# A change to a kernel

A Trainium2 kernel in raw Bass. Each change is traced through the code before it is run; then its result is given, and at the end why.

## The inputs

From the reference program:

~~~python
D_MODEL = 1024
BATCH = 1
SEQ = 1024
DEPTH = 1
GRID_W = 64
D_CONV = 512
CONV_WIDTH = 31
N_HEADS = 8
HEAD_DIM = 64
D_ATTN = N_HEADS * HEAD_DIM
WIN_H_MAX = 8
WIN_W = 16
N_EXPERTS = 64
TOP_K = 8
N_GROUPS = 8
TOPK_GROUPS = 4
D_EXPERT = 256
D_SHARED = 256
ROUTE_SCALE = 2.5
DISPATCH_BLOCK = 128
EPS = 1e-6
SPLITS = (D_CONV, 2 * D_CONV, 2 * D_CONV + D_ATTN, 2 * D_CONV + 2 * D_ATTN,
          2 * D_CONV + 3 * D_ATTN, 2 * D_CONV + 3 * D_ATTN + D_MODEL)
D_IN = 2 * D_CONV + 3 * D_ATTN + 2 * D_MODEL
kernel_name = 'hybrid_conformer_natten_moe_block'
_drawn_inputs = setup_inputs
def setup_inputs(seed: int = 0) -> dict:
    key = jax.random.key(seed)
    ks = jax.random.split(key, 24)
    L = DEPTH
    f32 = jnp.float32
    def nrm(k, shape, scale):
        return jax.random.normal(k, shape, f32) * scale
    return {
        'x': nrm(ks[0], (BATCH, SEQ, D_MODEL), 1.0),
        'norm_mix_g': 1.0 + nrm(ks[1], (L, D_MODEL), 0.02),
        'w_in': nrm(ks[2], (L, D_MODEL, D_IN), D_MODEL ** -0.5),
        'q_norm_g': 1.0 + nrm(ks[3], (L, HEAD_DIM), 0.02),
        'k_norm_g': 1.0 + nrm(ks[4], (L, HEAD_DIM), 0.02),
        'rpb': nrm(ks[5], (L, N_HEADS, 2 * WIN_H_MAX - 1, 2 * WIN_W - 1), 0.5),
        'conv_dw_w': nrm(ks[6], (L, CONV_WIDTH, 1, D_CONV), CONV_WIDTH ** -0.5),
        'conv_dw_b': nrm(ks[7], (L, D_CONV), 0.02),
        'conv_ln_g': 1.0 + nrm(ks[8], (L, D_CONV), 0.02),
        'conv_ln_b': nrm(ks[9], (L, D_CONV), 0.02),
        'w_conv_out': nrm(ks[10], (L, D_CONV, D_MODEL), D_CONV ** -0.5),
        'w_attn_out': nrm(ks[11], (L, D_ATTN, D_MODEL), D_ATTN ** -0.5),
        'w_o': nrm(ks[12], (L, D_MODEL, D_MODEL), D_MODEL ** -0.5),
        'norm_ffn_g': 1.0 + nrm(ks[13], (L, D_MODEL), 0.02),
        'w_router': nrm(ks[14], (L, D_MODEL, N_EXPERTS), D_MODEL ** -0.5),
        'router_bias': nrm(ks[15], (L, N_EXPERTS), 0.01),
        'w_exp_gate': nrm(ks[16], (L, N_EXPERTS, D_MODEL, D_EXPERT), D_MODEL ** -0.5),
        'w_exp_up': nrm(ks[17], (L, N_EXPERTS, D_MODEL, D_EXPERT), D_MODEL ** -0.5),
        'w_exp_down': nrm(ks[18], (L, N_EXPERTS, D_EXPERT, D_MODEL), D_EXPERT ** -0.5),
        'w_sh_gate': nrm(ks[19], (L, D_MODEL, D_SHARED), D_MODEL ** -0.5),
        'w_sh_up': nrm(ks[20], (L, D_MODEL, D_SHARED), D_MODEL ** -0.5),
        'w_sh_down': nrm(ks[21], (L, D_SHARED, D_MODEL), D_SHARED ** -0.5),
    }
def setup_inputs(seed=0):
    import zlib
    import numpy as np
    out = dict(_drawn_inputs(seed))
    spreads = {}
    factors = {'q_norm_g': 2.783, 'k_norm_g': 2.877}
    for name, (base, spread) in spreads.items():
        noise = np.random.default_rng([zlib.crc32(name.encode()), seed]).standard_normal(out[name].shape)
        drawn = base * np.exp(spread * noise) if base else spread * noise
        out[name] = __import__('jax').numpy.asarray(drawn.astype(out[name].dtype))
    for name, factor in factors.items():
        out[name] = (out[name] * factor).astype(out[name].dtype)
    return out
~~~

## The kernel

This version passes the check below. Parts that the changes do not touch are left out, as marked.

~~~python
from contextlib import ExitStack, nullcontext
import numpy as np
import concourse.bass as bass
from concourse import mybir
P = 128
T = 1024
D = 1024
NT = T // P
KD = D // P
D_CONV = 512
NC = D_CONV // P
TAPS = 31
PAD = TAPS // 2
CPAD = T + 2 * PAD
HEADS = 8
HD = 64
D_ATTN = HEADS * HD
PAIRS = HEADS // 2
GRID_W = 64
ROWS = T // GRID_W
WIN_H = 8
WIN_W = 16
WKEYS = WIN_H * GRID_W
RELH = 2 * WIN_H - 1
RELW = 2 * WIN_W - 1
RPB_PAD = 64
EXP = 64
GROUPS = 8
PER_GROUP = EXP // GROUPS
TOP_K = 8
F = 256
KF = F // P
WEXP = (2 * KD * F) + KF * D
MAXBLK = T * TOP_K // P + EXP
NBUF = 4
ROUTE_SCALE = 2.5
EPS = 1e-6
BIG = 65536.0
NEG = -1e30
ALU = mybir.AluOpType
ACT = mybir.ActivationFunctionType
F32 = mybir.dt.float32
I32 = mybir.dt.int32
BF16 = mybir.dt.bfloat16
SLOTC = 6
AX = mybir.AxisListType.X
C_ID, C_TRI, C_ONE, C_IOTA, C_MASK, C_ROW, C_EPS, C_PID, C_EMPTY, C_BASE = 0, 128, 256, 384, 512, 576, 584, 585, 586, 587
C_END = C_BASE + MAXBLK + 4
S_DW, S_DB, S_LG, S_LB, S_QG, S_KG, S_END = 0, NC * TAPS, NC * TAPS + 4, NC * TAPS + 8, NC * TAPS + 12, NC * TAPS + 13, NC * TAPS + 14
def build(nc, x, w_in, w_conv_out, w_attn_out, w_o, w_router, w_gate, w_up, w_down,
          w_sh_gate, w_sh_up, w_sh_down, mix_g, ffn_g, router_bias, rpb_rev, small, consts, out):
    with ExitStack() as ctx:
        def sb(name, cols, dt=F32):
            return ctx.enter_context(nc.sbuf_tensor(name, [P, cols], dt))
        def sem(name):
            return ctx.enter_context(nc.semaphore(name))
        h2_rows = nc.dram_tensor("h2_rows", [T, D], F32).ap()
        arena = sb("arena", 24704)
        qT = arena[:, 0:4096].rearrange("p (a t) -> p a t", a=PAIRS)
        kT = arena[:, 4096:8192].rearrange("p (a t) -> p a t", a=PAIRS)
        x_first = arena[:, 0:8192].rearrange("p (t d) -> p t d", t=NT)
# ... lines 62 to 66 left out
        conv_u = arena[:, 20608:24704].rearrange("p (c t) -> p c t", c=NC)
        rpb_raw = arena[:, 20608:20608 + PAIRS * RELH * GRID_W]
        h2T = arena[:, 16384:24576].rearrange("p (k t) -> p k t", k=KD)
        hx = sb("hx", 8192)
        hT = hx[:, :].rearrange("p (k t) -> p k t", k=KD)
        x2 = hx[:, :].rearrange("p (t d) -> p t d", t=NT)
        bias_t = sb("bias_t", PAIRS * RELH * GRID_W)
        biasT = bias_t[:, :].rearrange("p (a r c) -> p a r c", a=PAIRS, r=RELH)
        slot_key = bias_t[:, 0:512]
# ... lines 76 to 78 left out
        end_i = bias_t[:, 1352:1416].bitcast(I32)
# ... lines 80 to 84 left out
        hsT2 = [bias_t[:, 2048 + F * i:2048 + F * (i + 1)] for i in range(2)]
        silu2 = [bias_t[:, 2560 + F * i:2560 + F * (i + 1)] for i in range(2)]
        rt = bias_t[:, 3072:3328]
        wring = sb("wring", 8192)
        wchunk = [wring[:, 4096 * i:4096 * (i + 1)] for i in range(2)]
        onehot = [bias_t[:, o:o + NT * P // 2].bitcast(BF16).rearrange("p (t j) -> p t j", t=NT) for o in (512, 3328)]
        y_sb = [wring[:, 2048 + 1024 * i:2048 + 1024 * (i + 1)] for i in range(2)]
        wr_sb = wring[:, 4096 + 2048:4096 + 2048 + 512].rearrange("p (k e) -> p k e", k=KD)
        wshd_sb = wring[:, 4096:4096 + 2048].rearrange("p (k n) -> p k n", k=KF)
        wshgu_sb = wring[:, 0:4096].rearrange("p (g k f) -> p g k f", g=2, k=KD)
        xr_t = sb("xr_t", 2048)
        hr_t = sb("hr_t", 2048)
        xr = [xr_t[:, D * i:D * (i + 1)] for i in range(2)]
        hr = [hr_t[:, D * i:D * (i + 1)] for i in range(2)]
# ... lines 99 to 113 left out
        ps = [ctx.enter_context(nc.psum_tensor(f"ps{i}", [P, 512], F32)) for i in range(8)]
        s = {n: sem(n) for n in """const_in small_in row_in rpb_in x_in0 x_in1 x0_in x1_in x2_in x3_in x4_in x5_in x6_in x7_in w_in0 w_in1 wo_in vo_in misc_in
# ... lines 116 to 121 left out
            xo_done x2_ready h2_out h2_T h2T_evA h2T_evD r_done scores_ready
            sh_done shs_ready shh_ready shT_done shT_ev shd_done acc_ready
            rt_step sel_ready sum_ready cum_done blk_done tab_ready
            oh_step oh_ready idx_done idx_step xg_in0 xg_in1 xT_done xT_evA xT_evD gu_done silu_ready hs_ready
            hsT_done hsT_ev y_done y_evA y_evD y_out to_ready wl0 wl1 w_ready acc_out row_parts weight_ready weight_parts""".split()}
        def gchunk(slot, part, m):
            c = wchunk[slot]
            c = c[:, 0:2 * KD * P].rearrange("p (k n) -> p k n", k=KD) if part == "gate" else c[:, 2 * KD * P:2 * (KD + NC) * P].rearrange("p (k n) -> p k n", k=NC)
            return c[:, :, P * (m % 2):P * (m % 2) + P]
# ... lines 131 to 138 left out
        NPLAIN = len(plain)
        wload = [0, 0]
        chunk_at = []
        for i in range(NPLAIN + KD):
# ... lines 143 to 145 left out
            chunk_at.append((slot, wload[slot]))
        def chunk_used(eng, i):
            if i < NPLAIN:
                name, n = (("ag_done", NC), ("ag_done", 2 * NC), ("qk_done", NT), ("qk_done", 2 * NT), ("v_done", NT))[i]
            else:
                name, n = "m_done", 4 * (i - NPLAIN + 1)
            eng.wait_ge(s[name], n)
        def chunk_here(eng, i):
            eng.wait_ge(s[f"w_in{chunk_at[i][0]}"], chunk_at[i][1])
        def arena_w(e4, part):
            base = e4 * WEXP
            if part == "gu":
                return arena[:, bass.ds(base, 2 * KD * F)].rearrange("p (g k f) -> p g k f", g=2, k=KD)
            return arena[:, bass.ds(base + 2 * KD * F, KF * D)].rearrange("p (k n) -> p k n", k=KF)
        AG_STEPS = [(0, 0), (1, 0), (0, 1), (1, 1), (2, 0), (2, 1), (3, 0), (3, 1)]
        LN_STEP = 10
        scores = [rt[:, EXP * i:EXP * (i + 1)] for i in range(2)]
# ... lines 163 to 184 left out
        def load_plain(sp, i):
            slot = chunk_at[i][0]
            c = wchunk[slot].rearrange("p (k n) -> p k n", k=KD)
            at = 0
            for c0, n in plain[i]:
                sp.dma_start(c[:, :, at:at + n], w_in_k[:, :, c0:c0 + n]).then_inc(s[f"w_in{slot}"], 16)
                at += n
        def load_gates(sp, g):
            i = NPLAIN + g
            chunk_used(sp, i - 2)
            slot = chunk_at[i][0]
            c = wchunk[slot]
            c0 = 2 * P * (g % 4)
            gate0, w_k = ((GB0, ao_k), (GA0, co_k))[g // 4]
            sp.dma_start(c[:, 0:2 * KD * P].rearrange("p (k n) -> p k n", k=KD), w_in_k[:, :, gate0 + c0:gate0 + c0 + 2 * P]).then_inc(s[f"w_in{slot}"], 16)
            sp.dma_start(c[:, 2 * KD * P:2 * (KD + NC) * P].rearrange("p (k n) -> p k n", k=NC), w_k[:, :, c0:c0 + 2 * P]).then_inc(s[f"w_in{slot}"], 16)
        def load_expert(sp, e, buf, par):
            gu = arena_w(buf, "gu")
            for g, w in ((0, w_gate), (1, w_up)):
                sp.dma_start(gu[:, g].rearrange("p k f -> p (k f)"), w[bass.ds(e, 1)].rearrange("e (p k) f -> p (e k f)", k=KD)
                             ).then_inc(s[f"wl{par}"], 16)
            sp.dma_start(arena_w(buf, "dn").rearrange("p k n -> p (k n)"), w_down[bass.ds(e, 1)].rearrange("e (p k) n -> p (e k n)", k=KF)
                         ).then_inc(s[f"wl{par}"], 16)
        def expert_here(sp, e, par):
            if isinstance(e, int):
                v = 48 * (e // 2 + 1)
            else:
                v = 24 * e + (48 if par == 0 else 24)
            sp.wait_ge(s[f"wl{par}"], v)
            sp.sem_inc(s["w_ready"], 1)
        def query_block(pool, r, a):
            for hh in range(2):
                pr = slice(64 * hh, 64 * hh + 64)
                pool.tensor_copy(qblk[a % 2][pr, 64 * hh:64 * hh + 64], qT[pr, a, bass.ds(r * GRID_W, GRID_W)]
                                 ).then_inc(s["qblk_ready"], 1)
        def gather(pool, b, u, last_token):
            if isinstance(b, int):
                pool.wait_ge(s["idx_step"], 3 * b + 3)
                if b >= 2:
                    pool.wait_ge(s["xT_done"], b - 1)
            else:
                steps, turned = pool.to_reg(3 * b + 3), pool.to_reg(b - 1)
                pool.wait_ge(s["h2_out"], 16 * NT)
                pool.wait_ge(s["idx_step"], steps)
                pool.wait_ge(s["xT_done"], turned)
            pool.indirect_dma_start(hr[u % 2], None, h2_rows, bass.IndirectOffsetOnAxis(ap=idx_i[:, u:u + 1], axis=0),
                                    bounds_check=last_token, oob_is_err=False).then_inc(s[f"xg_in{u % 2}"], 16)
        def expert_of(eng, b):
            return eng.value_load(blk_i[0:1, bass.ds(b, 1)], min_val=0, max_val=EXP - 1)
        def window(r):
            if isinstance(r, int):
                return min(max(r - WIN_H // 2, 0), ROWS - WIN_H)
            first = (r > WIN_H // 2) * (r - WIN_H // 2) - (r > ROWS - WIN_H // 2) * (r - (ROWS - WIN_H // 2))
            return first.with_bounds(min_val=0, max_val=ROWS - WIN_H)
        def value_tile(r0):
            return (r0 % 2) * NT + r0 // 2
        def key_start(pe, r):
            return window(r) * GRID_W if isinstance(r, int) else pe.snap(window(r) * GRID_W)
        def value_start(pe, r):
            if isinstance(r, int):
                return value_tile(window(r)) * D_ATTN
            return pe.snap(value_tile(pe.snap(window(r))) * D_ATTN)
        def all_rows(eng, row):
            row(0, first=True)
            with eng.Fori(0, (ROWS - 2) // 2) as q:
                row(q * 2 + 1)
                row(q * 2 + 2)
            row(ROWS - 1, last=True)
        def score(pe, it, a, k0):
            pe.wait_ge(s["qblk_ready"], 2 * it + 2)
            mm = pe.matmul(ps[a][:, :], qblk[a % 2][:, :], kT[:, a, bass.ds(k0, WKEYS)], start=True, stop=True)
            mm.then_inc(s["s_done"], 1)
        def turn_p(pe, it, a):
            pe.wait_ge(s["p_ready"], it + 3)
            pe.wait_ge(s["pT_ev"], it + 1)
            for j in range(4):
                mm = pe.transpose(ps[4 + a % 2][:, P * j:P * j + P], half[4 + a % 2][:, P * j:P * j + P], ident)
            mm.then_inc(s["pT_done"], 1)
        def values(pe, it, a, v0):
            pe.wait_ge(s["pT_ev"], it + 3)
            pe.wait_ge(s["o_ev"], it + 4)
            for j in range(4):
                mm = pe.matmul(ps[6][:, 0:P], half[6 + a % 2][:, P * j:P * j + P],
                               arena[:, bass.ds(v0 + (8192 + j * D_ATTN + a * P), P)], start=(j == 0), stop=(j == 3))
            mm.then_inc(s["o_done"], 1)
        def turn_o(pe, it, a):
            pe.wait_ge(s["o_ev"], it + 5)
            pe.wait_ge(s["oT_ev"], 2 * it + 2)
            pe.transpose(ps[7][:, 0:P], osb[a % 2][:, :], ident).then_inc(s["oT_done"], 1)
        def slots(pe, b, par, e):
            pe.wait_ge(s["oh_ready"], b + 1)
            if not (isinstance(b, int) and b == 0):
                pe.wait_ge(s["idx_step"], 3 * b)
            for t in range(NT):
                mm = pe.matmul(ps[6][:, 256:256 + SLOTC], onehot[par][:, t, :], slot_tab[:, bass.ds(SLOTC * e + SLOTC * EXP * t, SLOTC)],
                               start=(t == 0), stop=(t == NT - 1))
            mm.then_inc(s["idx_done"], 1)
        def turn_x(pe, b, par):
            pe.wait_ge(s[f"xg_in{par}"], 8 * b + (16 if par == 0 else 8))
            if not (isinstance(b, int) and b == 0):
                pe.wait_ge(s["xT_evA"], b)
                pe.wait_ge(s["xT_evD"], b)
            for k in range(KD):
                mm = pe.transpose(ps[k // 4][:, P * (k % 4):P * (k % 4) + P], hr[par][:, k * P:(k + 1) * P], ident)
            mm.then_inc(s["xT_done"], 1)
        def gate_up(pe, b, par, e):
            pe.wait_ge(s["w_ready"], e + 1)
            pe.wait_ge(s["xT_evA"], b + 1)
            pe.wait_ge(s["xT_evD"], b + 1)
            if not (isinstance(b, int) and b == 0):
                pe.wait_ge(s["hs_ready"], b)
            for k in range(KD):
                mm = pe.matmul(ps[2 + par][:, :], xr[par][:, k * P:(k + 1) * P], gu_cols(e, k), start=(k == 0), stop=(k == KD - 1))
            mm.then_inc(s["gu_done"], 1)
        def turn_h(pe, b, par):
            pe.wait_ge(s["hs_ready"], b + 2)
            pe.wait_ge(s["hsT_ev"], b + 1)
            for k in range(KF):
                mm = pe.transpose(ps[7][:, P * k:P * k + P], hs2[par][:, P * k:P * k + P], ident)
            mm.then_inc(s["hsT_done"], 1)
        def down(pe, b, par, e):
            pe.wait_ge(s["hsT_ev"], b + 2)
            pe.wait_ge(s["y_evA"], b + 1)
            pe.wait_ge(s["y_evD"], b + 1)
            for n in range(2):
                for k in range(KF):
                    mm = pe.matmul(ps[4 + n][:, :], hsT2[par][:, P * k:P * k + P], dn_cols(e, k, n), start=(k == 0), stop=(k == KF - 1))
            mm.then_inc(s["y_done"], 1)
        def gu_cols(e, k):
            buf = (e % NBUF) * WEXP
            return arena[:, bass.ds(buf + k * F, KD * F + F)].rearrange("p (a f) -> p a f", f=F)[:, ::KD, :]
        def dn_cols(e, k, n):
            return arena[:, bass.ds((e % NBUF) * WEXP + (2 * KD * F + k * D + 512 * n), 512)]
        def rms_act(act, count, t, src):
            act.activation(hr[t % 2], src, ACT.Square, accum_out=st[:, t:t + 1]).then_inc(s["ssq_ready"], 1)
            act.wait_ge(s["ssq_ready"], count + 1)
            act.activation(st[:, 8 + t:9 + t], st[:, t:t + 1], ACT.Sqrt, bias=eps, scale=1.0 / D).then_inc(s["rms_ready"], 1)
        def hT_act(act, t):
            act.wait_ge(s["h_T"], t + 1)
            act.activation(hT[:, 0:4, P * t:P * t + P], ps[2 * (t % 2)][:, :].rearrange("p (k t) -> p k t", k=4), ACT.Copy).then_inc(s["hT_evA"], 1)
        def copy_pT(act, it, a):
            act.wait_ge(s["pT_done"], it + 3)
            act.wait_ge(s["o_done"], it + 1)
            act.activation(half[6 + a % 2], ps[4 + a % 2][:, :], ACT.Copy).then_inc(s["pT_ev"], 1)
        def copy_xT_act(act, b, par):
            act.wait_ge(s["xT_done"], b + 1)
            if not (isinstance(b, int) and b == 0):
                act.wait_ge(s["gu_done"], b)
            act.activation(xr[par][:, 0:512], ps[0][:, :], ACT.Copy).then_inc(s["xT_evA"], 1)
        def copy_hT(act, b, par):
            act.wait_ge(s["hsT_done"], b + 2)
            act.activation(hsT2[par], ps[7][:, 0:F], ACT.Copy).then_inc(s["hsT_ev"], 1)
        def store_acc(act, j):
            act.wait_ge(s["acc_ready"], 2 * (j + 1))
            act.dma_start(out_t[j], x2[:, j, :]).then_inc(s["acc_out"], 16)
        def all_blocks(eng, nblk, body):
            for u in range(4):
                body(u, u)
            with eng.Fori(1, MAXBLK // 4) as q:
                with eng.If(nblk > q * 4):
                    for u in range(4):
                        body(q * 4 + u, u)
        def silu_act(act, b, par):
            act.wait_ge(s["gu_done"], b + 2)
            if not (isinstance(b, int) and b == 0):
                act.wait_ge(s["hs_ready"], b)
            act.activation(silu2[par], ps[2 + par][:, 0:F], ACT.Silu).then_inc(s["silu_ready"], 1)
# ... lines 352 to 369 left out
        def tap_start(i):
            return min(3 * min(i, 2 * NT) + 5 * min(max(i - 2 * NT, 0), NT) + 4 * max(i - 3 * NT, 0), NC * TAPS)
        def bias_max(dve, it, a, d0):
            dve.wait_ge(s["s_done"], it + 1)
            dve.tensor_tensor(half[a].rearrange("p (r c) -> p r c", r=WIN_H), ps[a][:, :].rearrange("p (r c) -> p r c", r=WIN_H),
                              biasT[:, a, bass.ds(d0, WIN_H), :], ALU.add).then_inc(s["s_biased"], 1)
            dve.wait_ge(s["s_biased"], it + 1)
            dve.tensor_reduce(st[:, 80 + a:81 + a], half[a], AX, ALU.max, negate=True).then_inc(s["negmax_ready"], 1)
        def out_rows(dve, it, a):
            dve.wait_ge(s["p_ready"], it + 3)
            dve.reciprocal(st[:, 96 + a:97 + a], st[:, 88 + a:89 + a]).then_inc(s["rowinv_ready"], 1)
            dve.wait_ge(s["rowinv_ready"], it + 1)
            dve.wait_ge(s["o_done"], it + 3)
            dve.wait_ge(s["oT_done"], it + 1)
            dve.tensor_scalar(osb[a % 2][:, :], ps[6][:, 0:P], st[:, 96 + a:97 + a], None, ALU.mult).then_inc(s["o_ev"], 1)
        def out_cols(dve, it, a, r):
            dve.wait_ge(s["oT_done"], it + 3)
            for hh in range(2):
                pr = slice(64 * hh, 64 * hh + 64)
                dve.tensor_copy(attnT[pr, a, bass.ds(r * GRID_W, GRID_W)], ps[7][pr, 64 * hh:64 * hh + 64]
                                ).then_inc(s["oT_ev"], 1)
# ... lines 391 to 421 left out
            dve.tensor_scalar(weight[t % 2], r_mo, r_inv, ROUTE_SCALE, ALU.mult, ALU.mult).then_inc(s["weight_ready"], 1)
        def one_hot(dve, b, par):
            e = 0 if isinstance(b, int) and b == 0 else expert_of(dve, b)
            keys = slot_key.rearrange("p (t e) -> p e t", t=NT)[:, bass.ds(e, 1), :].rearrange("p e t -> p (e t)")
            dve.tensor_scalar(gcol[par], keys, cst[:, bass.ds(C_BASE + b, 1)], None, ALU.subtract).then_inc(s["oh_step"], 1)
            dve.wait_ge(s["oh_step"], b + 1)
            if not (isinstance(b, int) and b < 2):
                dve.wait_ge(s["idx_done"], b - 1)
            dve.tensor_tensor(onehot[par], gcol[par].unsqueeze(2).to_broadcast([P, NT, P]), iota.unsqueeze(1).to_broadcast([P, NT, P]), ALU.is_equal
                              ).then_inc(s["oh_ready"], 1)
        def slot_rows(dve, b, u):
            dve.wait_ge(s["idx_done"], b + 1)
            if not (isinstance(b, int) and b < 4):
                dve.wait_ge(s["to_ready"], b - 3)
            dve.tensor_reduce(slot_w2[:, :, u], ps[6][:, 256:256 + SLOTC].rearrange("p (a c) -> p a c", a=2), AX, ALU.add).then_inc(s["idx_step"], 1)
            dve.wait_ge(s["idx_step"], 3 * b + 1)
            dve.tensor_scalar(idx_i[:, u:u + 1], slot_w2[:, 0, u:u + 1], BIG, None, ALU.add).then_inc(s["idx_step"], 1)
            dve.tensor_scalar(idx_i[:, 8 + u:9 + u], slot_w2[:, 0, u:u + 1], BIG, cst[:, C_EMPTY:C_EMPTY + 1], ALU.add, ALU.min
                              ).then_inc(s["idx_step"], 1)
        def copy_xT_dve(dve, b, par):
            dve.wait_ge(s["xT_done"], b + 1)
            if not (isinstance(b, int) and b == 0):
                dve.wait_ge(s["gu_done"], b)
            dve.tensor_copy(xr[par][:, 512:1024], ps[1][:, :]).then_inc(s["xT_evD"], 1)
        def weigh(dve, b, u):
            par = u % 2
            dve.wait_ge(s["silu_ready"], b + 1)
            dve.wait_ge(s["idx_step"], 3 * b + 3)
            if not (isinstance(b, int) and b == 0):
                dve.wait_ge(s["hsT_done"], b)
            dve.scalar_tensor_tensor(out=hs2[par].rearrange("p (k q) -> p q k", k=KF), in0=silu2[par].rearrange("p (q k) -> p q k", k=KF),
                                     scalar=slot_w2[:, 1, u:u + 1], in1=ps[2 + par][:, F:2 * F].rearrange("p (q k) -> p q k", k=KF),
                                     op0=ALU.mult, op1=ALU.mult).then_inc(s["hs_ready"], 1)
        block = ctx.enter_context(nc.Block())
        @block.sync
        def _(sp):
            sp.dma_start(x_first[:, 0, :], x_t[0]).then_inc(s["x0_in"], 16)
            sp.dma_start(cst[:, :], consts).then_inc(s["const_in"], 16)
            sp.dma_start(gate_row[:, :], mix_g.partition_broadcast(P)).then_inc(s["row_in"], 16)
            for t in range(1, NT):
                sp.dma_start(x_first[:, t, :], x_t[t]).then_inc(s[f"x{t}_in"], 16)
                if t == 3:
                    load_plain(sp, 0)
            sp.dma_start(sml[:, :], small).then_inc(s["small_in"], 16)
            load_plain(sp, 1)
            for i in range(2, NPLAIN):
                chunk_used(sp, i - 2)
                load_plain(sp, i)
            load_gates(sp, 0)
            sp.wait_ge(s["v_ev"], NT)
            sp.dma_start(v_rows[0:64, NT:2 * NT - 1, :], v_rows[64:128, 0:NT - 1, :]).then_inc(s["vo_in"], 16)
            sp.dma_start(v_rows[64:128, NT:2 * NT - 1, :], v_rows[0:64, 1:NT, :]).then_inc(s["vo_in"], 16)
            load_gates(sp, 1)
            for g in range(2, 6):
                load_gates(sp, g)
            sp.wait_ge(s["m_done"], 2 * KD)
            sp.dma_start(wo_sb, w_o.rearrange("(k p) n -> p k n", p=P)).then_inc(s["wo_in"], 16)
            sp.dma_start(gate_row[:, :], ffn_g.partition_broadcast(P)).then_inc(s["row_in"], 16)
            for g in range(6, 8):
                load_gates(sp, g)
            sp.wait_ge(s["merged_ready"], 2 * KD)
            for t in range(NT):
                if t >= 2:
                    sp.wait_ge(s["x2_ready"], 2 * (t - 1))
                sp.dma_start(xr[t % 2], x_t[t]).then_inc(s[f"x_in{t % 2}"], 16)
                if t == 0:
                    chunk_used(sp, NPLAIN + 7)
                    sp.dma_start(rb_row, router_bias.partition_broadcast(P)).then_inc(s["misc_in"], 16)
                    sp.dma_start(wr_sb, w_router.rearrange("(p k) e -> p k e", k=KD)).then_inc(s["misc_in"], 16)
                    sp.dma_start(wshgu_sb[:, 0], w_sh_gate.rearrange("(p k) f -> p k f", k=KD)).then_inc(s["misc_in"], 16)
                    sp.dma_start(wshgu_sb[:, 1], w_sh_up.rearrange("(p k) f -> p k f", k=KD)).then_inc(s["misc_in"], 16)
                    sp.dma_start(wshd_sb, w_sh_down.rearrange("(p k) n -> p k n", k=KF)).then_inc(s["misc_in"], 16)
            sp.wait_ge(s["xo_done"], 2 * NT)
            for e in range(NBUF):
                if e == 2:
                    sp.wait_ge(s["sh_done"], NT)
                load_expert(sp, e, e, e % 2)
                if e:
                    expert_here(sp, e - 1, (e - 1) % 2)
            sp.wait_ge(s["tab_ready"], 3)
            with sp.Fori(0, EXP // NBUF - 1) as q:
                for j in range(NBUF):
                    last = sp.value_load(end_i[0:1, bass.ds(q * NBUF + j, 1)], min_val=0, max_val=MAXBLK)
                    sp.wait_ge(s["y_done"], last)
                    load_expert(sp, q * NBUF + (NBUF + j), j, j % 2)
                    expert_here(sp, q * NBUF + (NBUF + j - 1), (j - 1) % 2)
            expert_here(sp, EXP - 1, 1)
        @block.gpsimd
        def _(pool):
            for c in range(NC):
# ... lines 512 to 548 left out
                pool.tensor_copy(tab[:, :, :, i], row_less_big.unsqueeze(2).to_broadcast([P, NT, EXP])).then_inc(s["row_parts"], 1)
# ... lines 550 to 552 left out
                    pool.tensor_tensor(row_less_big, row_less_big, tab[:, :, 0, i], ALU.subtract).then_inc(s["row_parts"], 1)
# ... lines 554 to 561 left out
                    pool.tensor_copy(tab[:, t, :, 3 + i], w).then_inc(s["weight_parts"], 1)
# ... lines 563 to 565 left out
                        pool.tensor_tensor(w, w, tab[:, t, :, 3 + i], ALU.subtract).then_inc(s["weight_parts"], 1)
# ... lines 567 to 575 left out
            def body(b, u):
                gather(pool, b + 3, (u + 3) % 4, last_token)
                copied, before, named = pool.to_reg(b + 2), pool.to_reg(16 * b), pool.to_reg(b + 1)
                pool.wait_ge(s["acc_out"], 16 * (NT + 1))
                if not (isinstance(b, int) and b == 0):
                    pool.wait_ge(s["y_out"], before)
                pool.tensor_copy(to_i[:, 0:1], idx_i[:, 8 + u:9 + u]).then_inc(s["to_ready"], 1)
                pool.wait_ge(s["acc_out"], 16 * (NT + 1))
                pool.wait_ge(s["to_ready"], named)
                pool.wait_ge(s["y_evA"], copied)
                pool.wait_ge(s["y_evD"], copied)
                pool.indirect_dma_start(out, bass.IndirectOffsetOnAxis(ap=to_i[:, 0:1], axis=0),
                                        y_sb[u % 2], None, bounds_check=last_row, oob_is_err=True, compute_op=ALU.add
                                        ).then_inc(s["y_out"], 16)
# ... lines 590 to 592 left out
        def _(pe):
# ... lines 594 to 621 left out
            def value_rows(t):
                if t >= 2:
                    pe.wait_ge(s["v_ev"], t - 1)
                for k in range(KD):
                    mm = pe.matmul(ps[4 + t % 2][:, :], hT[:, k, P * t:P * t + P], wchunk[0][:, 512 * k:512 * k + 512],
                                   start=(k == 0), stop=(k == KD - 1))
                mm.then_inc(s["v_done"], 1)
# ... lines 629 to 791 left out
            pe.sem_inc(s["gu_done"], 1)
            pe.sem_inc(s["hsT_done"], 1)
            nblk = pe.value_load(end_i[0:1, EXP - 1:EXP], min_val=0, max_val=MAXBLK)
            turn_x(pe, 0, 0)
            pe.wait_ge(s["acc_ready"], 2 * NT)
            gate_up(pe, 0, 0, 0)
            turn_x(pe, 1, 1)
            turn_h(pe, 0, 0)
            gate_up(pe, 1, 1, expert_of(pe, 1))
            def body(b, u):
                slots(pe, b + 3, (u + 1) % 2, expert_of(pe, b + 3))
                turn_x(pe, b + 2, u % 2)
                down(pe, b, u % 2, expert_of(pe, b))
                turn_h(pe, b + 1, (u + 1) % 2)
                gate_up(pe, b + 2, u % 2, expert_of(pe, b + 2))
            all_blocks(pe, nblk, body)
        @block.scalar
        def _(act):
            act.wait_ge(s["const_in"], 16)
            def rms(t):
                act.wait_ge(s[f"x{t}_in"], 16)
                if t >= 2:
                    act.wait_ge(s["h_T"], t - 1)
                rms_act(act, t, t, x_first[:, t, :])
            def sigmoid(it):
                act.wait_ge(s["ag_done"], it + 1)
                if it >= 2:
                    act.wait_ge(s["u_ready"], it - 1)
                act.activation(half[it % 2], ps[5 + 2 * (it % 2)][:, :], ACT.Sigmoid).then_inc(s["sig_ready"], 1)
# ... lines 821 to 871 left out
            def squares(n):
                if n:
                    act.wait_ge(s["var_done"], 1)
                for c in range(NC):
                    act.wait_ge(s["cen_ready"], n * NC + c + 1)
                    act.activation(half[2 + c], conv_u[:, c, 512 * n:512 * n + 512], ACT.Square).then_inc(s["csq_ready"], 1)
            def deviation(n):
                act.wait_ge(s["var_done"], n + 1)
                if n:
                    act.wait_ge(s["lrstd_ready"], 1)
                act.activation(half[6], ps[6 + n][:, :], ACT.Sqrt, bias=eps, scale=1.0 / D_CONV).then_inc(s["sd_ready"], 1)
            def conv_silu(n):
                for c in range(NC):
                    act.wait_ge(s["un_ready"], n * NC + c + 1)
                    act.activation(conv_u[:, c, 512 * n:512 * n + 512], conv_u[:, c, 512 * n:512 * n + 512], ACT.Silu,
                                   scale=sml[:, S_LG + c:S_LG + c + 1], bias=sml[:, S_LB + c:S_LB + c + 1]).then_inc(s["uT_ready"], 1)
# ... lines 888 to 921 left out
            for i in range(NT + 1):
# ... lines 923 to 927 left out
                if i >= 1:
                    j = i - 1
                    act.wait_ge(s["shT_done"], j + 1)
                    if j >= 2:
                        act.wait_ge(s["shd_done"], 2 * (j - 1))
                    act.activation(hsT2[j % 2], ps[7][:, 0:F], ACT.Copy).then_inc(s["shT_ev"], 1)
                if i >= 2:
                    store_acc(act, i - 2)
            store_acc(act, NT - 1)
            act.dma_start(out_t[NT], x2[:, 0, :]).then_inc(s["acc_out"], 16)
            act.wait_ge(s["tab_ready"], 3)
            nblk = act.value_load(end_i[0:1, EXP - 1:EXP], min_val=0, max_val=MAXBLK)
            act.sem_inc(s["hsT_ev"], 1)
            act.sem_inc(s["y_evA"], 1)
            copy_xT_act(act, 0, 0)
            silu_act(act, 0, 0)
            copy_xT_act(act, 1, 1)
            copy_hT(act, 0, 0)
            def body(b, u):
                silu_act(act, b + 1, (u + 1) % 2)
                copy_xT_act(act, b + 2, u % 2)
                act.wait_ge(s["y_done"], b + 1)
                if not (isinstance(b, int) and b < 2):
                    act.wait_ge(s["y_out"], 16 * b - 16)
                act.activation(y_sb[u % 2][:, 0:512], ps[4][:, :], ACT.Copy).then_inc(s["y_evA"], 1)
                copy_hT(act, b + 1, (u + 1) % 2)
            all_blocks(act, nblk, body)
        @block.vector
        def _(dve):
            def norm(t):
                norm_rows(dve, t, t, x_first[:, t, :], t >= 2 and ("h_T", t - 1), hr[t % 2])
            def copy_hT_dve(j):
                dve.wait_ge(s["h_T"], j + 1)
                dve.tensor_copy(hT[:, 4:8, P * j:P * j + P], ps[2 * (j % 2) + 1][:, :].rearrange("p (k t) -> p k t", k=4)).then_inc(s["hT_evD"], 1)
            def glu(it):
                c, n = AG_STEPS[it]
                dve.wait_ge(s["sig_ready"], it + 1)
                dve.tensor_tensor(conv_in[:, c, PAD + 512 * n:PAD + 512 * n + 512], ps[4 + 2 * (it % 2)][:, :],
                                  half[it % 2], ALU.mult).then_inc(s["u_ready"], 1)
# ... lines 967 to 1020 left out
            def center(n):
                dve.wait_ge(s["mu_done"], n + 1)
                for c in range(NC):
                    u = conv_u[:, c, 512 * n:512 * n + 512]
                    dve.scalar_tensor_tensor(out=u, in0=ps[4 + n][:, :], scalar=-1.0 / D_CONV, in1=u, op0=ALU.mult, op1=ALU.add).then_inc(s["cen_ready"], 1)
# ... lines 1026 to 1056 left out
            def step(ins):
                count[0] += 1
                ins.then_inc(s["rt_step"], 1)
                dve.wait_ge(s["rt_step"], count[0])
# ... lines 1061 to 1097 left out
            def block_table():
                dve.wait_ge(s["blk_done"], 1)
                dve.tensor_copy(blk_i[0:1, 0:MAXBLK], ps[5][0:1, P:P + MAXBLK]).then_inc(s["tab_ready"], 1)
                dve.wait_ge(s["tab_ready"], 3)
# ... lines 1102 to 1127 left out
            nblk = dve.value_load(end_i[0:1, EXP - 1:EXP], min_val=0, max_val=MAXBLK)
            dve.sem_inc(s["hs_ready"], 1)
            dve.sem_inc(s["y_evD"], 1)
            copy_xT_dve(dve, 0, 0)
            weigh(dve, 0, 0)
            copy_xT_dve(dve, 1, 1)
            def body(b, u):
                weigh(dve, b + 1, (u + 1) % 4)
                slot_rows(dve, b + 3, (u + 3) % 4)
                copy_xT_dve(dve, b + 2, u % 2)
                one_hot(dve, b + 4, u % 2)
                dve.wait_ge(s["y_done"], b + 1)
                if not (isinstance(b, int) and b < 2):
                    dve.wait_ge(s["y_out"], 16 * b - 16)
                dve.tensor_copy(y_sb[u % 2][:, 512:1024], ps[5][:, :]).then_inc(s["y_evD"], 1)
            all_blocks(dve, nblk, body)
def _constants():
    p = np.arange(P)
    c = np.zeros((P, C_END), np.float32)
    c[:, C_ID:C_ID + P] = np.eye(P)
    c[:, C_TRI:C_TRI + P] = p[:, None] < p[None, :]
    c[:, C_ONE:C_ONE + P] = 1.0
    c[:, C_IOTA:C_IOTA + P] = p[None, :]
    q = p % GRID_W
    start = np.clip(q - WIN_W // 2, 0, GRID_W - WIN_W)
    col = np.arange(GRID_W)[None, :]
    c[:, C_MASK:C_MASK + GRID_W] = (col >= start[:, None]) & (col < start[:, None] + WIN_W)
    t = np.arange(NT)[None, :]
    c[:, C_ROW:C_ROW + NT] = P * t + p[:, None] - BIG
    c[:, C_EMPTY] = T + p
    c[:, C_EPS] = EPS
    c[:, C_PID] = p
    c[:, C_BASE:C_BASE + MAXBLK + 4] = P * np.arange(MAXBLK + 4)[None, :]
    return c
def kernel(x, norm_mix_g, w_in, q_norm_g, k_norm_g, rpb, conv_dw_w, conv_dw_b, conv_ln_g, conv_ln_b, w_conv_out,
# ... lines 1163 to 1165 left out
    def chan(v):
        return np.asarray(v).reshape(NC, P, -1).transpose(1, 0, 2).reshape(P, -1)
    small = np.concatenate([chan(np.asarray(conv_dw_w)[0, :, 0, :].T), chan(conv_dw_b[0]), chan(conv_ln_g[0]), chan(conv_ln_b[0]),
                            np.tile(np.asarray(q_norm_g)[0], 2)[:, None], np.tile(np.asarray(k_norm_g)[0], 2)[:, None]], axis=1)
# ... lines 1170 to 1180 left out
    args = [nc.dram_tensor(k, v.shape, mybir.dt.from_np(v.dtype), kind="ExternalInput").ap() for k, v in arrays.items()]
    out = nc.dram_tensor("out", (T + P, D), F32, kind="ExternalOutput").ap()
# ... lines 1183 to 1186 left out
~~~

## The check

Each version is built for the chip and then run in the instruction-level simulator with its race detector on. The run must end, and the outputs must be finite and agree with the reference within bounds. A version can fail by a data race, a semaphore race, a deadlock, NaN or inf, wrong values, a read of memory that it has not written, or a refusal by the build. The simulator fills memory that was never written with NaN and refuses most reads of bytes that still belong to an earlier tile.

## Change 1, to the kernel above

~~~diff
--- before.py
+++ after.py
@@ -25,14 +25,18 @@
 RELW = 2 * WIN_W - 1
 RPB_PAD = 64
 EXP = 64
+ARENA = 24704
 GROUPS = 8
 PER_GROUP = EXP // GROUPS
 TOP_K = 8
 F = 256
 KF = F // P
-WEXP = (2 * KD * F) + KF * D
+GU = 2 * KD * F
+DN = KF * D
+HALF_GU = GU // 2
 MAXBLK = T * TOP_K // P + EXP
-NBUF = 4
+NGU = 2
+NDN = 4
 ROUTE_SCALE = 2.5
 EPS = 1e-6
 BIG = 65536.0
@@ -42,6 +46,7 @@
 F32 = mybir.dt.float32
 I32 = mybir.dt.int32
 BF16 = mybir.dt.bfloat16
+F32R = mybir.dt.float32r
 SLOTC = 6
 AX = mybir.AxisListType.X
 C_ID, C_TRI, C_ONE, C_IOTA, C_MASK, C_ROW, C_EPS, C_PID, C_EMPTY, C_BASE = 0, 128, 256, 384, 512, 576, 584, 585, 586, 587
@@ -55,7 +60,9 @@
         def sem(name):
             return ctx.enter_context(nc.semaphore(name))
         h2_rows = nc.dram_tensor("h2_rows", [T, D], F32).ap()
-        arena = sb("arena", 24704)
+        main_at = -(-nc.sbuf_base // 32) * 32
+        main = sb("main", ARENA + 8192 + 2048)
+        arena = main[:, 0:ARENA]
         qT = arena[:, 0:4096].rearrange("p (a t) -> p a t", a=PAIRS)
         kT = arena[:, 4096:8192].rearrange("p (a t) -> p a t", a=PAIRS)
         x_first = arena[:, 0:8192].rearrange("p (t d) -> p t d", t=NT)
@@ -67,9 +74,15 @@
         conv_u = arena[:, 20608:24704].rearrange("p (c t) -> p c t", c=NC)
         rpb_raw = arena[:, 20608:20608 + PAIRS * RELH * GRID_W]
         h2T = arena[:, 16384:24576].rearrange("p (k t) -> p k t", k=KD)
-        hx = sb("hx", 8192)
-        hT = hx[:, :].rearrange("p (k t) -> p k t", k=KD)
-        x2 = hx[:, :].rearrange("p (t d) -> p t d", t=NT)
+        hx = main[:, ARENA:ARENA + 8192]
+        hT = hx.rearrange("p (k t) -> p k t", k=KD)
+        x2 = hx.rearrange("p (t d) -> p t d", t=NT)
+        xr_t = main[:, ARENA + 8192:ARENA + 8192 + 2048]
+        raw_gu = main[:, 0:NGU * GU]
+        raw_dn = main[:, NGU * GU:NGU * GU + NDN * DN]
+        PARTS = NGU * GU + NDN * DN
+        w_lo = nc.alloc_sbuf_tensor_at("w_lo", [P, 2 * GU], F32R, offset=main_at + 4 * PARTS)
+        w_hi = nc.alloc_sbuf_tensor_at("w_hi", [P, 2 * GU], F32R, offset=main_at + 4 * (PARTS + 2 * GU))
         bias_t = sb("bias_t", PAIRS * RELH * GRID_W)
         biasT = bias_t[:, :].rearrange("p (a r c) -> p a r c", a=PAIRS, r=RELH)
         slot_key = bias_t[:, 0:512]
@@ -85,14 +98,16 @@
         hsT2 = [bias_t[:, 2048 + F * i:2048 + F * (i + 1)] for i in range(2)]
         silu2 = [bias_t[:, 2560 + F * i:2560 + F * (i + 1)] for i in range(2)]
         rt = bias_t[:, 3072:3328]
+        wring_at = -(-nc.sbuf_base // 32) * 32
         wring = sb("wring", 8192)
+        x_hi = nc.alloc_sbuf_tensor_at("x_hi", [P, 2 * D], F32R, offset=wring_at + 4 * 4096)
+        x_lo = nc.alloc_sbuf_tensor_at("x_lo", [P, 2 * D], F32R, offset=wring_at + 4 * 6144)
         wchunk = [wring[:, 4096 * i:4096 * (i + 1)] for i in range(2)]
         onehot = [bias_t[:, o:o + NT * P // 2].bitcast(BF16).rearrange("p (t j) -> p t j", t=NT) for o in (512, 3328)]
         y_sb = [wring[:, 2048 + 1024 * i:2048 + 1024 * (i + 1)] for i in range(2)]
         wr_sb = wring[:, 4096 + 2048:4096 + 2048 + 512].rearrange("p (k e) -> p k e", k=KD)
         wshd_sb = wring[:, 4096:4096 + 2048].rearrange("p (k n) -> p k n", k=KF)
         wshgu_sb = wring[:, 0:4096].rearrange("p (g k f) -> p g k f", g=2, k=KD)
-        xr_t = sb("xr_t", 2048)
         hr_t = sb("hr_t", 2048)
         xr = [xr_t[:, D * i:D * (i + 1)] for i in range(2)]
         hr = [hr_t[:, D * i:D * (i + 1)] for i in range(2)]
@@ -122,8 +137,8 @@
             xo_done x2_ready h2_out h2_T h2T_evA h2T_evD r_done scores_ready
             sh_done shs_ready shh_ready shT_done shT_ev shd_done acc_ready
             rt_step sel_ready sum_ready cum_done blk_done tab_ready
-            oh_step oh_ready idx_done idx_step xg_in0 xg_in1 xT_done xT_evA xT_evD gu_done silu_ready hs_ready
-            hsT_done hsT_ev y_done y_evA y_evD y_out to_ready wl0 wl1 w_ready acc_out row_parts weight_ready weight_parts""".split()}
+            oh_step oh_ready idx_done idx_step xg_in0 xg_in1 xT_done xT_hi xT_lo gu_done silu_ready hs_ready
+            hsT_done hsT_ev y_done y_evA y_evD y_out to_ready gl0 gl1 dl0 dl1 dl2 dl3 gu_here dn_here w_hi_ready w_lo_ready acc_out row_parts weight_ready weight_parts""".split()}
         def gchunk(slot, part, m):
             c = wchunk[slot]
             c = c[:, 0:2 * KD * P].rearrange("p (k n) -> p k n", k=KD) if part == "gate" else c[:, 2 * KD * P:2 * (KD + NC) * P].rearrange("p (k n) -> p k n", k=NC)
@@ -152,11 +167,6 @@
             eng.wait_ge(s[name], n)
         def chunk_here(eng, i):
             eng.wait_ge(s[f"w_in{chunk_at[i][0]}"], chunk_at[i][1])
-        def arena_w(e4, part):
-            base = e4 * WEXP
-            if part == "gu":
-                return arena[:, bass.ds(base, 2 * KD * F)].rearrange("p (g k f) -> p g k f", g=2, k=KD)
-            return arena[:, bass.ds(base + 2 * KD * F, KF * D)].rearrange("p (k n) -> p k n", k=KF)
         AG_STEPS = [(0, 0), (1, 0), (0, 1), (1, 1), (2, 0), (2, 1), (3, 0), (3, 1)]
         LN_STEP = 10
         scores = [rt[:, EXP * i:EXP * (i + 1)] for i in range(2)]
@@ -198,20 +208,20 @@
             gate0, w_k = ((GB0, ao_k), (GA0, co_k))[g // 4]
             sp.dma_start(c[:, 0:2 * KD * P].rearrange("p (k n) -> p k n", k=KD), w_in_k[:, :, gate0 + c0:gate0 + c0 + 2 * P]).then_inc(s[f"w_in{slot}"], 16)
             sp.dma_start(c[:, 2 * KD * P:2 * (KD + NC) * P].rearrange("p (k n) -> p k n", k=NC), w_k[:, :, c0:c0 + 2 * P]).then_inc(s[f"w_in{slot}"], 16)
-        def load_expert(sp, e, buf, par):
-            gu = arena_w(buf, "gu")
+        def load_gu(sp, e, par):
+            gu = raw_gu[:, GU * par:GU * (par + 1)].rearrange("p (g k f) -> p g k f", g=2, k=KD)
             for g, w in ((0, w_gate), (1, w_up)):
                 sp.dma_start(gu[:, g].rearrange("p k f -> p (k f)"), w[bass.ds(e, 1)].rearrange("e (p k) f -> p (e k f)", k=KD)
-                             ).then_inc(s[f"wl{par}"], 16)
-            sp.dma_start(arena_w(buf, "dn").rearrange("p k n -> p (k n)"), w_down[bass.ds(e, 1)].rearrange("e (p k) n -> p (e k n)", k=KF)
-                         ).then_inc(s[f"wl{par}"], 16)
-        def expert_here(sp, e, par):
-            if isinstance(e, int):
-                v = 48 * (e // 2 + 1)
-            else:
-                v = 24 * e + (48 if par == 0 else 24)
-            sp.wait_ge(s[f"wl{par}"], v)
-            sp.sem_inc(s["w_ready"], 1)
+                             ).then_inc(s[f"gl{par}"], 16)
+        def load_dn(sp, e, j):
+            sp.dma_start(raw_dn[:, DN * j:DN * (j + 1)], w_down[bass.ds(e, 1)].rearrange("e (p k) n -> p (e k n)", k=KF)
+                         ).then_inc(s[f"dl{j}"], 16)
+        def gu_in(sp, e, par):
+            sp.wait_ge(s[f"gl{par}"], 32 * (e // 2 + 1) if isinstance(e, int) else 16 * e + (32 if par == 0 else 16))
+            sp.sem_inc(s["gu_here"], 1)
+        def dn_in(sp, turns, j):
+            sp.wait_ge(s[f"dl{j}"], 16 * turns)
+            sp.sem_inc(s["dn_here"], 1)
         def query_block(pool, r, a):
             for hh in range(2):
                 pr = slice(64 * hh, 64 * hh + 64)
@@ -282,19 +292,21 @@
         def turn_x(pe, b, par):
             pe.wait_ge(s[f"xg_in{par}"], 8 * b + (16 if par == 0 else 8))
             if not (isinstance(b, int) and b == 0):
-                pe.wait_ge(s["xT_evA"], b)
-                pe.wait_ge(s["xT_evD"], b)
+                pe.wait_ge(s["xT_lo"], 2 * b)
             for k in range(KD):
                 mm = pe.transpose(ps[k // 4][:, P * (k % 4):P * (k % 4) + P], hr[par][:, k * P:(k + 1) * P], ident)
             mm.then_inc(s["xT_done"], 1)
         def gate_up(pe, b, par, e):
-            pe.wait_ge(s["w_ready"], e + 1)
-            pe.wait_ge(s["xT_evA"], b + 1)
-            pe.wait_ge(s["xT_evD"], b + 1)
+            pe.wait_ge(s["w_hi_ready"], 2 * e + 2)
+            pe.wait_ge(s["w_lo_ready"], 2 * e + 2)
+            pe.wait_ge(s["xT_hi"], 2 * b + 2)
+            pe.wait_ge(s["xT_lo"], 2 * b + 2)
             if not (isinstance(b, int) and b == 0):
                 pe.wait_ge(s["hs_ready"], b)
             for k in range(KD):
-                mm = pe.matmul(ps[2 + par][:, :], xr[par][:, k * P:(k + 1) * P], gu_cols(e, k), start=(k == 0), stop=(k == KD - 1))
+                cols = slice(D * par + P * k, D * par + P * k + P)
+                for i, (xp, wp) in enumerate(((x_hi, w_hi), (x_hi, w_lo), (x_lo, w_hi))):
+                    mm = pe.matmul(ps[2 + par][:, :], xp[:, cols], gu_cols(wp, e, k), start=(k == 0 and i == 0), stop=(k == KD - 1 and i == 2))
             mm.then_inc(s["gu_done"], 1)
         def turn_h(pe, b, par):
             pe.wait_ge(s["hs_ready"], b + 2)
@@ -303,6 +315,7 @@
                 mm = pe.transpose(ps[7][:, P * k:P * k + P], hs2[par][:, P * k:P * k + P], ident)
             mm.then_inc(s["hsT_done"], 1)
         def down(pe, b, par, e):
+            pe.wait_ge(s["dn_here"], e + 1)
             pe.wait_ge(s["hsT_ev"], b + 2)
             pe.wait_ge(s["y_evA"], b + 1)
             pe.wait_ge(s["y_evD"], b + 1)
@@ -310,11 +323,28 @@
                 for k in range(KF):
                     mm = pe.matmul(ps[4 + n][:, :], hsT2[par][:, P * k:P * k + P], dn_cols(e, k, n), start=(k == 0), stop=(k == KF - 1))
             mm.then_inc(s["y_done"], 1)
-        def gu_cols(e, k):
-            buf = (e % NBUF) * WEXP
-            return arena[:, bass.ds(buf + k * F, KD * F + F)].rearrange("p (a f) -> p a f", f=F)[:, ::KD, :]
+        def gu_cols(w, e, k):
+            return w[:, bass.ds((e % 2) * GU + k * F, KD * F + F)].rearrange("p (a f) -> p a f", f=F)[:, ::KD, :]
         def dn_cols(e, k, n):
-            return arena[:, bass.ds((e % NBUF) * WEXP + (2 * KD * F + k * D + 512 * n), 512)]
+            return raw_dn[:, bass.ds((e % NDN) * DN + (k * D + 512 * n), 512)]
+        def first_block(eng, b, e, e_before, split):
+            if isinstance(b, int) and b == 0:
+                split(eng, b, e)
+            else:
+                with eng.If(e > e_before):
+                    split(eng, b, e)
+        def split_hi(act, b, e):
+            act.wait_ge(s["gu_here"], e + 1)
+            if not (isinstance(b, int) and b == 0):
+                act.wait_ge(s["gu_done"], b)
+            for j in range(2):
+                act.activation(w_hi[:, bass.ds((e % 2) * GU + j * HALF_GU, HALF_GU)], raw_gu[:, bass.ds((e % NGU) * GU + j * HALF_GU, HALF_GU)],
+                               ACT.Copy).then_inc(s["w_hi_ready"], 1)
+        def split_lo(dve, b, e):
+            for j in range(2):
+                dve.wait_ge(s["w_hi_ready"], 2 * e + (1 + j))
+                dve.tensor_tensor(w_lo[:, bass.ds((e % 2) * GU + j * HALF_GU, HALF_GU)], raw_gu[:, bass.ds((e % NGU) * GU + j * HALF_GU, HALF_GU)],
+                                  w_hi[:, bass.ds((e % 2) * GU + j * HALF_GU, HALF_GU)], ALU.subtract).then_inc(s["w_lo_ready"], 1)
         def rms_act(act, count, t, src):
             act.activation(hr[t % 2], src, ACT.Square, accum_out=st[:, t:t + 1]).then_inc(s["ssq_ready"], 1)
             act.wait_ge(s["ssq_ready"], count + 1)
@@ -330,7 +360,8 @@
             act.wait_ge(s["xT_done"], b + 1)
             if not (isinstance(b, int) and b == 0):
                 act.wait_ge(s["gu_done"], b)
-            act.activation(xr[par][:, 0:512], ps[0][:, :], ACT.Copy).then_inc(s["xT_evA"], 1)
+            for j in range(2):
+                act.activation(x_hi[:, D * par + 512 * j:D * par + 512 * j + 512], ps[j][:, :], ACT.Copy).then_inc(s["xT_hi"], 1)
         def copy_hT(act, b, par):
             act.wait_ge(s["hsT_done"], b + 2)
             act.activation(hsT2[par], ps[7][:, 0:F], ACT.Copy).then_inc(s["hsT_ev"], 1)
@@ -439,10 +470,10 @@
             dve.tensor_scalar(idx_i[:, 8 + u:9 + u], slot_w2[:, 0, u:u + 1], BIG, cst[:, C_EMPTY:C_EMPTY + 1], ALU.add, ALU.min
                               ).then_inc(s["idx_step"], 1)
         def copy_xT_dve(dve, b, par):
-            dve.wait_ge(s["xT_done"], b + 1)
-            if not (isinstance(b, int) and b == 0):
-                dve.wait_ge(s["gu_done"], b)
-            dve.tensor_copy(xr[par][:, 512:1024], ps[1][:, :]).then_inc(s["xT_evD"], 1)
+            for j in range(2):
+                dve.wait_ge(s["xT_hi"], 2 * b + (1 + j))
+                dve.tensor_tensor(x_lo[:, D * par + 512 * j:D * par + 512 * j + 512], ps[j][:, :],
+                                  x_hi[:, D * par + 512 * j:D * par + 512 * j + 512], ALU.subtract).then_inc(s["xT_lo"], 1)
         def weigh(dve, b, u):
             par = u % 2
             dve.wait_ge(s["silu_ready"], b + 1)
@@ -492,20 +523,30 @@
                     sp.dma_start(wshgu_sb[:, 1], w_sh_up.rearrange("(p k) f -> p k f", k=KD)).then_inc(s["misc_in"], 16)
                     sp.dma_start(wshd_sb, w_sh_down.rearrange("(p k) n -> p k n", k=KF)).then_inc(s["misc_in"], 16)
             sp.wait_ge(s["xo_done"], 2 * NT)
-            for e in range(NBUF):
-                if e == 2:
-                    sp.wait_ge(s["sh_done"], NT)
-                load_expert(sp, e, e, e % 2)
-                if e:
-                    expert_here(sp, e - 1, (e - 1) % 2)
+            for e in range(NGU):
+                load_gu(sp, e, e)
+            for e in range(NDN):
+                load_dn(sp, e, e)
+            for e in range(NGU):
+                gu_in(sp, e, e)
+            for e in range(NDN - 1):
+                dn_in(sp, 1, e)
             sp.wait_ge(s["tab_ready"], 3)
-            with sp.Fori(0, EXP // NBUF - 1) as q:
-                for j in range(NBUF):
-                    last = sp.value_load(end_i[0:1, bass.ds(q * NBUF + j, 1)], min_val=0, max_val=MAXBLK)
+            for e in range(2, 4):
+                sp.wait_ge(s["w_lo_ready"], 2 * e - 2)
+                load_gu(sp, e, e % 2)
+                gu_in(sp, e, e % 2)
+            with sp.Fori(0, EXP // NDN - 1) as q:
+                for j in range(NDN):
+                    e = q * NDN + (NDN + j)
+                    sp.wait_ge(s["w_lo_ready"], 2 * e - 2)
+                    load_gu(sp, e, j % 2)
+                    last = sp.value_load(end_i[0:1, bass.ds(q * NDN + j, 1)], min_val=0, max_val=MAXBLK)
                     sp.wait_ge(s["y_done"], last)
-                    load_expert(sp, q * NBUF + (NBUF + j), j, j % 2)
-                    expert_here(sp, q * NBUF + (NBUF + j - 1), (j - 1) % 2)
-            expert_here(sp, EXP - 1, 1)
+                    load_dn(sp, e, j)
+                    gu_in(sp, e, j % 2)
+                    dn_in(sp, q + (2 if j else 1), (j - 1) % NDN)
+            dn_in(sp, EXP // NDN, NDN - 1)
         @block.gpsimd
         def _(pool):
             for c in range(NC):
@@ -794,8 +835,8 @@
             nblk = pe.value_load(end_i[0:1, EXP - 1:EXP], min_val=0, max_val=MAXBLK)
             turn_x(pe, 0, 0)
             pe.wait_ge(s["acc_ready"], 2 * NT)
+            turn_x(pe, 1, 1)
             gate_up(pe, 0, 0, 0)
-            turn_x(pe, 1, 1)
             turn_h(pe, 0, 0)
             gate_up(pe, 1, 1, expert_of(pe, 1))
             def body(b, u):
@@ -939,13 +980,19 @@
             nblk = act.value_load(end_i[0:1, EXP - 1:EXP], min_val=0, max_val=MAXBLK)
             act.sem_inc(s["hsT_ev"], 1)
             act.sem_inc(s["y_evA"], 1)
+            act.wait_ge(s["acc_out"], 16 * (NT + 1))
+            first_block(act, 0, 0, None, split_hi)
             copy_xT_act(act, 0, 0)
+            e1 = expert_of(act, 1)
+            first_block(act, 1, e1, 0, split_hi)
+            copy_xT_act(act, 1, 1)
             silu_act(act, 0, 0)
-            copy_xT_act(act, 1, 1)
             copy_hT(act, 0, 0)
+            first_block(act, 2, expert_of(act, 2), e1, split_hi)
             def body(b, u):
                 silu_act(act, b + 1, (u + 1) % 2)
                 copy_xT_act(act, b + 2, u % 2)
+                first_block(act, b + 3, expert_of(act, b + 3), expert_of(act, b + 2), split_hi)
                 act.wait_ge(s["y_done"], b + 1)
                 if not (isinstance(b, int) and b < 2):
                     act.wait_ge(s["y_out"], 16 * b - 16)
@@ -1128,9 +1175,13 @@
             nblk = dve.value_load(end_i[0:1, EXP - 1:EXP], min_val=0, max_val=MAXBLK)
             dve.sem_inc(s["hs_ready"], 1)
             dve.sem_inc(s["y_evD"], 1)
+            first_block(dve, 0, 0, None, split_lo)
             copy_xT_dve(dve, 0, 0)
+            e1 = expert_of(dve, 1)
+            first_block(dve, 1, e1, 0, split_lo)
+            copy_xT_dve(dve, 1, 1)
             weigh(dve, 0, 0)
-            copy_xT_dve(dve, 1, 1)
+            first_block(dve, 2, expert_of(dve, 2), e1, split_lo)
             def body(b, u):
                 weigh(dve, b + 1, (u + 1) % 4)
                 slot_rows(dve, b + 3, (u + 3) % 4)
@@ -1140,6 +1191,7 @@
                 if not (isinstance(b, int) and b < 2):
                     dve.wait_ge(s["y_out"], 16 * b - 16)
                 dve.tensor_copy(y_sb[u % 2][:, 512:1024], ps[5][:, :]).then_inc(s["y_evD"], 1)
+                first_block(dve, b + 3, expert_of(dve, b + 3), expert_of(dve, b + 2), split_lo)
             all_blocks(dve, nblk, body)
 def _constants():
     p = np.arange(P)
~~~

### Trace

1. The diff, hunk by hunk.
- Constants: `ARENA`, `GU`=4096, `DN`=2048, `HALF_GU`=2048, `NGU`=2, `NDN`=4 and `F32R` replace `WEXP` and `NBUF`.
- Allocation: `arena`, `hx` and `xr_t` become slices of `main`. `w_lo`, `w_hi`, `x_hi`, `x_lo` are F32R tensors placed over `main` and `wring`.
- Semaphores: out go `xT_evA xT_evD wl0 wl1 w_ready`; in come `xT_hi xT_lo gl0 gl1 dl0..dl3 gu_here dn_here w_hi_ready w_lo_ready`.
- Loaders: `load_gu`, `load_dn`, `gu_in`, `dn_in`.
- PE: `turn_x`, `gate_up` (three products), `down`, `gu_cols`, `dn_cols`, prelude order.
- ACT and DVE: `split_hi`, `split_lo`, `first_block`, the two `copy_xT` helpers, preludes and bodies.
- SP: the expert load loop.

2. Space and overlap. `main` has 24704+8192+2048 = 34944 columns, exactly the sum of the three tensors it replaces, and the aliases add none. `PARTS` = 8192+8192 = 16384. So `raw_gu` is 0..8192, `raw_dn` 8192..16384, `w_lo` 16384..24576, `w_hi` 24576..32768. `w_lo` lies on `h2T`; `w_hi` lies on the arena's last 128 columns and on `x2` (24704..32896). `x_hi` is `wring` 4096..6144, over `wshd_sb`; `x_lo` is 6144..8192, over `wr_sb`. `y_sb` is 2048..4096, disjoint.
The alias addresses rest on `nc.sbuf_base` rounded up to 32 being where the next tensor lands, which is builder behaviour. 24704*4 and 4096*4 are multiples of 32, so no slice is misaligned.

3. Does a split overwrite `x2` or the shared weights while they are in use? ACT runs `act.wait_ge(s["acc_out"], 16 * (NT + 1))` before its first split: all nine stores out of `x2` have landed, and `acc_ready` came before them, so the shared expert is finished. `x_hi` is written after that on the same engine. DVE writes `w_lo` only after `w_hi_ready`, and `x_lo` only after `xT_hi`, both produced by ACT after that wait. These overlaps are ordered.

4. First raw loads. After `xo_done` >= 16, SP writes columns 0..16384. The earlier code wrote 0..12288 at this point and held 12288 upward until `sh_done`. Is 12288..16384 still live? The `sh_done` hold guarded `h2T`, which starts at 16384. The value rows lie within 8192..16384 (2*NT - 1 tiles of 512, read at `v0 + (8192 + j * D_ATTN + a * P)`) and are consumed before the output projection. Lines 62 to 66, with other arena views, are left out; nothing printed uses that range after `xo_done`.

5. Raw weight slots. Loading expert e waits `w_lo_ready` >= 2e-2, which is 2(e-2)+2: both halves of expert e-2 are subtracted. `split_lo` follows `w_hi_ready`, so ACT's read is finished too. For e=2 the value is 2, for e=3 it is 4, for e=63 it is 124. `gl` counts: e=4 gives 16*4+32 = 96, three loads of 32; e=5 gives 16*5+16 = 96. Each previous load on a `gl` is awaited in full by `gu_in` before the next is issued, so two loads never share a partial count. The DMA page of the Trainium skill says only the full count means landed, and all waits use full counts.

6. Down slots. `load_dn(e, j)` waits `y_done` >= `end_i[e-4]`, so expert e-4 has left slot j. `dn_in`: at q=0, j=0 it waits `dl3` >= 16 for expert 3; at j=1 `dl0` >= 32 for expert 4; at the end `dl3` >= 256 for expert 63. Totals: `dn_here` 3+60+1 = 64, `gu_here` 2+2+60 = 64.

7. Split slot reuse. `split_hi` for block B waits `gu_done` >= B. With the initial `pe.sem_inc(s["gu_done"], 1)` this means gate_up 0..B-2 are finished. Block B is the first of e and B-1 belongs to e-1, so the last block of e-2 is at most B-2: slot e%2 is free. `split_lo` inherits it through `w_hi_ready`. This closes provided experts step by one.

8. What if an expert has no block? `first_block` splits only on `e > e_before`, so a skipped expert would leave `w_hi_ready` two short and `gate_up` would wait for ever. 1024 tokens times 8 over 64 experts is 128 per expert, with normal router weights and bias scale 0.01, so an empty expert is very unlikely. Past `nblk`, the table's values come from left-out lines; a repeated 63 or a fall to 0 triggers no split.

9. Prelude. PE `turn_x(0)`; ACT splits 0 (`gu_here` >= 1), copies block 0; DVE does the low parts, so `xT_lo`=2. `turn_x(1)` waits 2 and runs. ACT splits block 1 if e1=1 (`gu_here` >= 2, `gu_done` >= 1 from the initial increment), copies block 1, then `silu_act(0)` waits `gu_done` >= 2. `gate_up(0)` comes after `turn_x(1)` on PE and needs 2, 2, 2, 2, all present. The reorder is needed because ACT now copies block 1 before silu 0, and it matches. Split of block 2 needs `gu_here` >= 3 in the extreme: SP waits `w_lo_ready` >= 2, met by expert 0.

10. Steady state, one block per expert. ACT body(1) splits block 4, e=4: `gu_here` >= 5 needs `w_lo_ready` >= 6 (expert 2, DVE prelude) and `y_done` >= 1 (`down(0)` in PE body 0). Generally body b with e at b+3 needs `y_done` >= `end_i[e-4]` <= b, so `down(b-1)` at the latest; that needs `y_evA` >= b, given by copies through b-2 plus the initial one, and `copy_hT(b-1)` from an earlier ACT body. Does `down` for expert e-1 wait on the same SP turn? Its `dn_here` follows `gu_in(e)`, whose needs are only e-2's split and e-4's downs, both earlier. No cycle. The last trip, e=63, has the same shape.

11. PSUM and x slots. ACT reads `ps[j]`, then DVE reads `ps[j]` after `xT_hi` >= 2b+1+j, so one bank never has both readers; ACT on bank 1 with DVE on bank 0 is a different bank. `turn_x(b)` waits `xT_lo` >= 2b, after both readers. `x_hi[par]` is rewritten after `gu_done` >= b, that is gate_up(b-2) done; `x_lo` follows `xT_hi`.

12. Legality and values. `gu_cols` upper end: 4096+1792+2304 = 8192, inside `w`; `::KD` over 9 picks gate and up. Each accumulation starts at k=0, i=0 and stops at k=7, i=2, in bank 2+par. Both matmul operands are F32R, written as F32R by ACT or DVE. DVE takes one PSUM input with `x_hi`, and two SBUF inputs start in one quadrant. High times high plus both cross terms drops only low times low. The Trainium skill does not say how an F32R write rounds; without rounding the low part would vanish and precision would fall to one F32R product.

13. `expert_of` on ACT reads `blk_i` after `tab_ready` >= 3, which includes the table copy. The semaphore list grows by 7, against the 256 on the core that the Trainium skill's overview gives, of which some are reserved.

14. Weighing. No ordering fault or cycle was found. The riskiest access is `w_hi` over `x2`, closed by the `acc_out` wait of 16*(NT+1). Remaining risk lies in alias placement, F32R rounding and an empty expert. A pass is forecast.

Verdict before the run: it passes the check (chance of passing: 76 in 100).

### Result

The version passed the check.

## Why change 1 passed

A near version failed with a semaphore race:

~~~text
SemaphoreRace: SP (I-142) waits for semaphore $212 dl0 >= 16, which can be met by SP (I-133) (incremented it to 16) and also by SP (I-135) (incremented it to 32): on hardware the wait may pass after either.
~~~

From that version to this one:

~~~diff
--- before.py
+++ after.py
@@ -139,5 +139,5 @@
             rt_step sel_ready sum_ready cum_done blk_done tab_ready
             oh_step oh_ready idx_done idx_step xg_in0 xg_in1 xT_done xT_hi xT_lo gu_done silu_ready hs_ready
-            hsT_done hsT_ev y_done y_evA y_evD y_out to_ready gl0 gl1 dl0 dl1 gu_here dn_here w_hi_ready w_lo_ready acc_out row_parts weight_ready weight_parts""".split()}
+            hsT_done hsT_ev y_done y_evA y_evD y_out to_ready gl0 gl1 dl0 dl1 dl2 dl3 gu_here dn_here w_hi_ready w_lo_ready acc_out row_parts weight_ready weight_parts""".split()}
         def gchunk(slot, part, m):
             c = wchunk[slot]
@@ -216,12 +216,11 @@
         def load_dn(sp, e, j):
             sp.dma_start(raw_dn[:, DN * j:DN * (j + 1)], w_down[bass.ds(e, 1)].rearrange("e (p k) n -> p (e k n)", k=KF)
-                         ).then_inc(s[f"dl{j % 2}"], 16)
-        def here(sp, name, per, e, par):
-            if isinstance(e, int):
-                v = 16 * per * (e // 2 + 1)
-            else:
-                v = 8 * per * e + (16 * per if par == 0 else 8 * per)
-            sp.wait_ge(s[("gl" if name == "gu_here" else "dl") + str(par)], v)
-            sp.sem_inc(s[name], 1)
+                         ).then_inc(s[f"dl{j}"], 16)
+        def gu_in(sp, e, par):
+            sp.wait_ge(s[f"gl{par}"], 32 * (e // 2 + 1) if isinstance(e, int) else 16 * e + (32 if par == 0 else 16))
+            sp.sem_inc(s["gu_here"], 1)
+        def dn_in(sp, turns, j):
+            sp.wait_ge(s[f"dl{j}"], 16 * turns)
+            sp.sem_inc(s["dn_here"], 1)
         def query_block(pool, r, a):
             for hh in range(2):
@@ -530,12 +529,12 @@
                 load_dn(sp, e, e)
             for e in range(NGU):
-                here(sp, "gu_here", 2, e, e)
+                gu_in(sp, e, e)
             for e in range(NDN - 1):
-                here(sp, "dn_here", 1, e, e % 2)
+                dn_in(sp, 1, e)
             sp.wait_ge(s["tab_ready"], 3)
             for e in range(2, 4):
                 sp.wait_ge(s["w_lo_ready"], 2 * e - 2)
                 load_gu(sp, e, e % 2)
-                here(sp, "gu_here", 2, e, e % 2)
+                gu_in(sp, e, e % 2)
             with sp.Fori(0, EXP // NDN - 1) as q:
                 for j in range(NDN):
@@ -546,7 +545,7 @@
                     sp.wait_ge(s["y_done"], last)
                     load_dn(sp, e, j)
-                    here(sp, "gu_here", 2, e, j % 2)
-                    here(sp, "dn_here", 1, q * NDN + (NDN + j - 1), (j - 1) % 2)
-            here(sp, "dn_here", 1, EXP - 1, 1)
+                    gu_in(sp, e, j % 2)
+                    dn_in(sp, q + (2 if j else 1), (j - 1) % NDN)
+            dn_in(sp, EXP // NDN, NDN - 1)
         @block.gpsimd
         def _(pool):
~~~

The four down loads are the easiest place to break. SP issues `load_dn(sp, e, e)` for experts 0 to 3 back to back, before any wait on a `dl` semaphore. The new `.then_inc(s[f"dl{j}"], 16)` gives each slot its own semaphore, so `dn_in(sp, 1, 0)`, which waits for 16, can be met only by expert 0's load. Later, expert 4 reloads `dl0` only after that wait, and `q + (2 if j else 1)` turns demand 32 for it; expert 7 reloads `dl3` after its 16 was awaited at j=0. One load per semaphore is in flight.

The near version used `dl{j % 2}`: experts 0 and 2 both raised `dl0` before the wait for 16. The message names exactly that: the wait at I-142, I-133 raising it to 16 and I-135 to 32. The rule comes from the message and agrees with the skill's DMA page: with two DMAs in flight on one semaphore, a wait can pass before the first has landed, so one semaphore per in-flight slot. On a chip, `down` might then read a partly loaded slot (not run).

The `gl` pairs also share a semaphore, but their wait asks for the sum, 32 per expert, and the next load on that parity follows the wait.

The trace in hindsight. The forecast was right. Step 6 decided it: its `dl` counts (16, 32, 256) and totals of 64 recount correctly, but it asked the question of loads sharing a count only in step 5, for `gl`. Step 9 is false in "The reorder is needed": with `gate_up` 0 before `turn_x` 1, ACT's copy of block 1 needs `gu_done` 1, from the initial increment, and `silu_act` 0 follows; no cycle arises. Steps 2, 4 and 12 rested on builder placement, left-out views and unknown F32R rounding; step 8 guessed that no expert is empty. The pass settles these for the checked run only, not for the chip or other inputs.

To carry over. When a load ring is deepened, count how many DMAs can be in flight on each semaphore before its first wait; give each slot its own semaphore unless the wait asks for the sum of all loads in flight, or every load it leaves out is ordered after the wait or after the loads it counts.
